# A change to a kernel

A Trainium2 kernel in Tile. Each change is traced through the code before it is run; then its result is given, and at the end why.

## The inputs

From the reference program:

~~~python
D_MODEL = 1024
BATCH = 1
SEQ = 1024
DEPTH = 2
MEM_LEN = 256
N_MIXERS = 3
HEAD_DIM = 64
N_MIX_HEADS = 12
MIX_WIDTH = N_MIX_HEADS * HEAD_DIM
N_MEM_HEADS = 4
MEM_WIDTH = N_MEM_HEADS * HEAD_DIM
OUT_WIDTH = MIX_WIDTH + MEM_WIDTH
Q_BLOCK = 128
MLA_Q_RANK = 256
MLA_KV_RANK = 128
MLA_NOPE_DIM = 64
MLA_ROPE_DIM = 32
MLA_QK_DIM = MLA_NOPE_DIM + MLA_ROPE_DIM
MLA_V_DIM = 64
ROPE_THETA = 10000.0
MOBA_BLOCK = 256
MOBA_TOPK = 3
D_FF = 2816
CONV_WIDTH = 3
EPS = 1e-6
POS_OFFSET_MAX = 1024
FOX_IN = 3 * MIX_WIDTH + N_MIX_HEADS + MEM_WIDTH
MLA_IN = MLA_Q_RANK + MLA_KV_RANK + MLA_ROPE_DIM + MEM_WIDTH
MOBA_IN = 3 * MIX_WIDTH + MEM_WIDTH
kernel_name = 'hybrid_fox_mla_moba_memxattn_convffn'
~~~

The reference program's inputs, by name, type and shape:

~~~text
x: float32 [1, 1024, 1024]
mem: float32 [1, 256, 1024]
positions: int32 [1, 1024]
norm_mix: float32 [2, 1024]
norm_ffn: float32 [2, 1024]
w_out: float32 [2, 1024, 1024]
mem_norm: float32 [1024]
w_mem_kv: float32 [1024, 512]
mem_q_gain: float32 [2, 64]
mem_k_gain: float32 [2, 64]
fox_w_in: float32 [1, 1024, 2572]
fox_b_f: float32 [1, 12]
fox_q_gain: float32 [1, 64]
fox_k_gain: float32 [1, 64]
mla_w_in: float32 [1, 1024, 672]
mla_qa_norm: float32 [1, 256]
mla_kva_norm: float32 [1, 128]
mla_w_q_up: float32 [1, 256, 1152]
mla_w_kv_up: float32 [1, 128, 1536]
mla_q_gain: float32 [1, 96]
mla_k_gain: float32 [1, 96]
moba_w_in: float32 [0, 1024, 2560]
moba_q_gain: float32 [0, 64]
moba_k_gain: float32 [0, 64]
ffn_w_up: float32 [2, 1024, 5632]
ffn_conv_w: float32 [2, 3, 5632]
ffn_conv_b: float32 [2, 5632]
ffn_w_down: float32 [2, 2816, 1024]
~~~

## The kernel

This version passes the check below. Parts that the changes do not touch are left out, as marked.

~~~python
from contextlib import ExitStack, nullcontext
import concourse.bass as bass
import concourse.tile as tile
from concourse import mybir
from concourse._compat import with_exitstack
F32 = mybir.dt.float32
F32R = mybir.dt.float32r
BF16 = mybir.dt.bfloat16
I32 = mybir.dt.int32
AF = mybir.ActivationFunctionType
OP = mybir.AluOpType
AX = mybir.AxisListType.X
# ... lines 13 to 62 left out
def hybrid_kernel(ctx: ExitStack, tc: tile.TileContext, A, out):
# ... lines 64 to 94 left out
    psum = ctx.enter_context(tc.tile_pool(name="psum", bufs=2, space=PSUM))
    def psS():
        return psum.tile([P, 1024], F32, name="psS", tag="S", bufs=2)
    def psO():
        return psum.tile([P, 512], F32, name="psO", tag="O", bufs=1)
    def psX():
        return psum.tile([P, 512], F32, name="psX", tag="X", bufs=3)
    ps_turn = [0]
    def psB():
        ps_turn[0] = (ps_turn[0] + 1) % 4
        return psX() if ps_turn[0] else psO()
# ... lines 106 to 159 left out
    def gains():
# ... lines 161 to 164 left out
        px = psX()
        transpose(px[:, 0:16], rows, ident[:16, :16])
        nc.vector.tensor_copy(g_cols, px[:, 0:16])
# ... lines 168 to 184 left out
    def sumsq(acc, src, n):
        junk = small.tile([P, 1024], BF16, name="junk", bufs=1)
        nc.scalar.activation(junk[:, :n], src, AF.Square, accum_out=acc)
# ... lines 188 to 211 left out
    def slot(name="slot", dt=F32):
        return pl.slots.tile([P, 1024], dt, name=name, tag="slot")
# ... lines 214 to 223 left out
    def attention(heads, leads, offset=0, bg=None, fill={}):
        def maxpass(h):
            mA = small.tile([P, 12], F32, name="mA")
            def chunk(segs, n, col):
                px = psX()
                width = segs[0][2]
                for qt, k0, nk, off, mc, mw in segs:
                    mm(px[:, off:off + nk], h.max_q(qt), h.max_k(k0, nk), True, True)
                    if mw:
                        mm(px[:, off + mc:off + mc + mw], idb, mQ[:, :mw], False, True)
                nc.vector.tensor_reduce(mA[:, col:col + n],
                                        px[:, :n * width].rearrange("p (a b) -> p a b", a=n), axis=AX, op=OP.max)
            def final():
                if len(h.max_chunks) > 4:
                    nc.vector.tensor_tensor(mA[:, 4:8], mA[:, 4:8], mA[:, 8:12], op=OP.max)
                px = psX()
                transpose(px[:8, :P], mA[:, 0:8], ident)
                row = small.tile([8, P], F32R, name="mrow")
                nc.vector.tensor_scalar(row, px[:8, :P], -1.0, None, op0=OP.mult)
# ... lines 243 to 273 left out
        def av_units(h, g, ph, plo):
            half, parts = h.groups[g]
            def hi(i):
                if i == 0 and (g == 0 or h.groups[g - 1][0] != half):
                    h.o[half] = psO()
# ... lines 279 to 293 left out
        def evacuate(h, half):
# ... lines 295 to 300 left out
            if half == 1:
                r, b = divmod(h.row, 2)
                nc.sync.dma_start(pl.sum[r][8 * b:8 * b + 8, :], h.oh[64:65, :])
                if b:
                    nc.sync.dma_start(pl.OT[r][64:128, :], h.oh[0:64, :])
                    later.append([LATER[0], lambda: norm1(r)])
                    later.append([LATER[1], lambda: norm2(r, 0)])
                    later.append([LATER[2], lambda: norm2(r, 1)])
# ... lines 309 to 317 left out
        def norm2(r, half):
            raw = pl.OT[r]
            hs = slice(half * 512, half * 512 + 512)
            px = psX()
            mm(px, sel4, pl.rows[r][:, hs], True, True)
            mul("v", raw[:, hs], raw[:, hs], px)
# ... lines 324 to 327 left out
        later, pend, los = [], [], []
        with tc.high_priority(offset=offset):
# ... lines 330 to 335 left out
        def tick():
            for a in list(later):
                a[0] -= 1
                if a[0] <= 0:
                    later.remove(a)
# ... lines 341 to 390 left out
        while len(later) > 3:
            tick()
        pin[0] = False
        return [a[1] for a in sorted(later, key=lambda a: a[0])]
# ... lines 395 to 408 left out
    def load_T(src, Th, Tl, tl0, tl1, gcol, n, half):
        px = psX()
        for i in range(4):
            transpose(px[:n, i * P:(i + 1) * P], src(half * 4 + i), ident)
        hs = slice(half * 512, half * 512 + 512)
        nc.scalar.activation(Th[0:n, hs], px[:n, :], AF.Identity, scale=gcol)
        nc.vector.scalar_tensor_tensor(Tl[tl0:tl1, hs], px[:n, :], gcol, Th[0:n, hs].bitcast(F32),
# ... lines 416 to 454 left out
    class MemHead(Head):
# ... lines 456 to 461 left out
        def prep(self):
# ... lines 463 to 475 left out
            def kt():
                g = gc(f"mem_k{self.L}", HD)
                px = psX()
                for t in range(2):
                    transpose(px[:64, t * P:(t + 1) * P], kmem[:, t, h * HD:(h + 1) * HD], ident)
                nc.scalar.activation(KA[0:64, :MEM], px[:64, :256], AF.Identity, scale=g)
                nc.vector.scalar_tensor_tensor(KB[64:128, :MEM], px[:64, :256], g, KA[0:64, :MEM].bitcast(F32),
# ... lines 483 to 527 left out
    def out_proj(L, load_x, after, rest, raws, new_w):
        for half in range(2):
# ... lines 530 to 544 left out
            def add(t, pb):
                nc.vector.tensor_tensor(X[t][:, hs], X[t][:, hs], pb, op=OP.add)
                if half == 1:
                    after(t)
# ... lines 549 to 562 left out
                    for i, (l, r) in enumerate(terms(order[-1:], t)):
                        mm(pbs[t], l, r, False, i == 2)
                    add(t, pbs[t])
                t0 = 4
            for t in range(t0, NT):
                pb = psB()
                mm3(pb, terms(order, t))
                add(t, pb)
    class FFN:
        PRODUCTS = {1: ("A11", "B11", "a"), 6: ("S2", "T2", "b"), 2: ("A12", "B21", "a"), 7: ("S3", "T3", "b"),
                    5: ("S1", "T1", "c"), 4: ("A22", "T4", "d"), 3: ("S4", "B22", "c")}
        FIRST = (1, 2, 6, 7, 4, 5, 3)
        ORDER = (1, 4, 6, 5, 7, 2, 3)
        LOOK = 5
        def __init__(self, L, side):
            self.L, self.side, self.other = L, side, "left" if side == "right" else "right"
            self.rp, self.fc = open_pool("f_raw", 3, side=side), open_pool("f_const", 1, side=side)
            self.cw = self.fc.tile([P, 4, 2 * NCH], F32, name="cw")
            self.raws, self.ops, self.sums, self.GW = {}, {}, {}, {}
            for c, j in ((0, 1), (0, 0), (1, 1)):
                self.load_up(c, j)
            self.x47, self.t1, self.t2, self.x03, self.hx = (open_pool(n, 1, side=side)
                                                             for n in ("x47", "f_T1", "f_T2", "x03", "f_gain"))
            for t in range(NT):
                X[t] = (self.x03 if t < 4 else self.x47).tile([P, D], F32, name=f"x{t}")
            self.T1, self.T2 = (p.tile([P, 4, 512], F32, name="f_T") for p in (self.t1, self.t2))
            self.gain = self.hx.tile([P, D], F32, name="f_gain")
            row_bcast(self.gain, A["norm_ffn"][L], D)
            self.norm = Norm(lambda t: X[t], self.gain)
        def ready(self, t):
            self.norm.stats(t)
            nc.sync.dma_start(xr_d[t * P:(t + 1) * P, :], X[t])
            self.norm.scale(t, X[t])
            if t >= 4:
                u = t - 4
                b12, b22 = X[t][:, 0:512], X[t][:, 512:1024]
                sub("v", self.T1[:, u], b12, X[u][:, 0:512])
                sub("v", self.T2[:, u], b22, self.T1[:, u])
                sub("p", b12, b22, b12)
        def load_up(self, c, j):
            raw = self.rp.tile([P, ND, P], F32, name="f_raw")
            col = j * DFF + c * P
            nc.sync.dma_start(raw, A["ffn_w_up"][self.L][:, col:col + P].rearrange("(c p) j -> p c j", p=P))
            self.raws[c, j] = raw
        def blocks(self, c):
            A1, A2 = (self.raws[c, j] for j in range(2))
            return {"A11": A1[:, 0:4], "A12": A1[:, 4:8], "A21": A2[:, 0:4], "A22": A2[:, 4:8]}
        def make_sums(self, c, *names):
            b = self.blocks(c)
            s = self.sums.setdefault(c, {})
            for n in names:
                s[n] = self.sp.tile([P, 4, P], F32, name=f"f_{n}")
            for n in names:
                if n == "S1":
                    nc.vector.tensor_tensor(s[n], b["A21"], b["A22"], op=OP.add)
                elif n == "S2":
                    sub("v", s[n], s["S1"], b["A11"])
                elif n == "S3":
                    sub("p", s[n], b["A11"], b["A21"])
                else:
                    sub("p", s[n], b["A12"], s["S2"])
        def make_op(self, c, k, le="p"):
            n = self.PRODUCTS[k][0]
            src = self.sums[c][n] if n[0] == "S" else self.blocks(c)[n]
            op = self.op.tile([P, 2, 4, P], F32R, name="f_op")
            split(op[:, 0], op[:, 1], src, "a", le)
            self.ops[c, k] = op
        def taps(self):
            L = self.L
            raw = self.cr.tile([P, S], F32, name="f_cv")[0:2 * NCH, 0:512].rearrange("p (a b) -> p a b", a=4)
            nc.scalar.dma_start(raw[:, 0:3, :], A["ffn_conv_w"][L].rearrange("k (c j) -> c k j", j=P))
            nc.scalar.dma_start(raw[:, 3, :], A["ffn_conv_b"][L].rearrange("(c j) -> c j", j=P))
            px = psB()
            for k in range(4):
                transpose(px[:, k * 44:(k + 1) * 44], raw[:, k, :], ident[:44, :44])
            copy("v", self.cw, px[:, :176].rearrange("p (a b) -> p a b", a=4))
        def block(self, name):
            src = {"B11": lambda t: X[t][:, 0:512], "B21": lambda t: X[t][:, 512:1024],
                   "T3": lambda t: X[t + 4][:, 0:512], "B22": lambda t: X[t + 4][:, 512:1024],
                   "T1": lambda t: self.T1[:, t], "T2": lambda t: self.T2[:, t], "T4": lambda t: self.T2[:, t]}[name]
# ... lines 643 to 665 stand in the diff
            self.begun.add(acc)
# ... lines 667 to 672 stand in the diff
            def add(o, x, y):
                nc.vector.tensor_tensor(o, x, y, op=OP.add)
            if k == 1:
                self.p1 = self.pu.tile([P, 512], F32, name="f_p1")
                copy("a", self.p1, acc["a"])
            elif k == 6:
                self.u2 = self.pu.tile([P, 512], F32, name="f_u2", bufs=1)
                add(self.u2, acc["b"], self.p1)
            elif k == 2:
                self.cg = self.cr.tile([P, S], F32, name="f_cg")
                copy("a", self.cg[:, head], acc["a"])
            elif k == 7:
                self.u3 = self.pu.tile([P, 512], F32, name="f_u3", bufs=1)
                add(self.u3, acc["b"], self.p1)
                self.cv = self.cr.tile([P, S], F32, name="f_cv")
            elif k == 3:
                add(self.cg[:, tail], acc["c"], self.u2)
            self.done.add(k)
            for need, o, x in (({7, 5}, tail, "c"), ({7, 4}, head, "d")):
                if k in need and self.done >= need:
                    add(self.cv[:, o], acc[x], self.u3)
            if k in (4, 5, 7) and self.done >= {4, 5, 7}:
                self.val = self.conv(c, 1, self.cv)
            if k == 3:
                gate = self.conv(c, 0, self.cg)
                mul("v", self.val, gate, self.val)
                self.g[c] = self.val
                self.acc, self.begun, self.done = {}, set(), set()
        def conv(self, c, j, src):
            ch, cw = j * NCH + c, self.cw
            v = self.cvp.tile([P, S], F32, name="f_v")
            nc.scalar.activation(v, src, AF.Identity, bias=cw[:, 3, ch:ch + 1], scale=cw[:, 2, ch:ch + 1])
            for k in (1, 2):
                nc.vector.scalar_tensor_tensor(v[:, k:], src[:, :S - k], cw[:, 2 - k, ch:ch + 1], v[:, k:],
                                               op0=OP.mult, op1=OP.add)
            if j == 0:
                nc.scalar.activation(v, v, AF.Silu)
            return v
        def store(self, c):
            nc.sync.dma_start(g_d[c * P:(c + 1) * P, :], self.g.pop(c))
        def look(self, n):
            if n >= len(self.seq):
                return
            c, k = self.seq[n]
            i = n - 7 * c
            if i == (0 if c else 2):
                self.make_sums(c, "S1", "S2")
            self.make_op(c, k)
            if i == 2:
                self.make_sums(c, "S3", "S4")
            if i == (3 if c else 4) and c + 1 < NCH:
                self.load_up(c + 1, 0)
            if i == 5 and c + 2 < NCH:
                self.load_up(c + 2, 1)
        def run(self, finish):
            self.hx.release()
            self.op, self.sp, self.pu, self.cr = (open_pool(n, b, side=self.other) for n, b in
                                                  (("f_op", 6), ("f_S", 1), ("f_pu", 2), ("f_cr", 1)))
            self.B, self.g, self.pools = {}, {}, []
            self.acc, self.begun, self.done = {}, set(), set()
            self.seq = [(c, k) for c in range(NCH) for k in (self.ORDER if c else self.FIRST)]
# ... lines 734 to 766 stand in the diff
                    self.load_down(0, 0, 0)
                    self.load_down(0, 1, 0)
                if n == len(self.seq) - 4:
                    p_end = tc.cur_priority
                    self.dlook(0)
                if n == len(self.seq) - 3:
                    self.dlook(1)
            for p in self.pools[::-1]:
                p.release()
            self.even, self.odd, self.op2 = (open_pool(n, b, side=self.other) for n, b in
                                             (("f_even", 1), ("f_odd", 1), ("f_op2", 4)))
            self.slots = [[pool.tile([P, S], F32, name=f"f_d{i}") for i in range(8)] for pool in (self.even, self.odd)]
            if self.side == "left":
                self.slots = [s[::-1] for s in self.slots]
            xp = open_pool("f_x", 1, side=self.side)
            for t in range(NT) if self.side == "right" else range(NT - 1, -1, -1):
                X[t] = xp.tile([P, D], F32, name=f"f_x{t}")
            urgent = lambda: tc.high_priority(offset=tc.cur_priority - p_end)
            with urgent():
                for n in range(2, len(self.blocks_of[0])):
                    dma = self.load_down(0, n, 0)
                with tc.issue_after(dma.ins):
                    for n in range(len(self.blocks_of[0])):
                        self.load_down(0, n, 1)
                    for t in range(NT):
                        dma = nc.sync.dma_start(X[t], xr_d[t * P:(t + 1) * P, :])
                self.dlook(2)
            self.behind(*self.seq[-1])
            with tc.issue_after(dma.ins):
                self.store(NCH - 1)
            self.slots[0] += [self.cr.tile([P, S], F32, name=n) for n in ("f_cv", "f_cg")]
            for n, (s, k, i) in enumerate(self.dseq):
                if (s, k, i) == (len(self.blocks_of) - 1, 3, 0):
                    self.p_tail = tc.cur_priority
                self.down(s, k, i, finish)
                if n:
                    with urgent() if n < 4 else nullcontext():
                        self.dlook(n + 2)
            pin[0] = False
            for p in (self.op2, self.odd, self.even, self.cr, self.pu, self.sp, self.op):
                p.release()
            self.xp = xp
        def close(self):
            for p in (self.xp, self.cvp, self.rp2, self.fc, self.rp):
                p.release()
        DOWN = {1: ("A11", "B11", 0, True, (0, 0)), 5: ("S1", "T1", 1, True, (1, 1)), 6: ("S2", "T2", 0, False, (0, 1)),
                3: ("S4", "B22", 1, False, (0, 1)), 7: ("S3", "T3", 0, False, (1, 1)), 2: ("A12", "B21", 1, True, (0, 0)),
                4: ("A22", "T4", 0, False, (1, 0))}
        BLOCKS = (4, 4, 3)
        TURN = (((None, None, None, None, 0, 1, 2, 3), (4, 5, 6, 7, 8, 9, 0, 1), (4, 5, 6, 7, 8, 9)),
                (range(8), range(8), range(2, 8)))
        DS = ((("S1", "p1a"), ("S2", "p1b"), ("S3", "u3"), ("S4", "u2")),) * 2 + ((("S1", "p1a"), ("S2", "u3"), ("S3", "S4")),)
        def plan_down(self):
            self.blocks_of, c = [], 0
            for n in self.BLOCKS:
                self.blocks_of.append([c + 2 * i for i in range(n)])
                c += 2 * n
            self.dseq = [(s, k, i) for s, cs in enumerate(self.blocks_of) for k in self.DOWN for i in range(len(cs))]
            self.dops, self.dT, self.D, self.dtiles = {}, {}, {}, {}
        def sum_tile(self, n):
            if n not in self.dtiles:
                self.dtiles[n] = (self.sp.tile([P, 4, P], F32, name="f_" + n).rearrange("p a b -> p (a b)") if n[0] == "S"
                                  else self.pu.tile([P, 512], F32, name="f_" + n[:2], bufs=2 if n[0] == "p" else 1))
            return self.dtiles[n]
        def load_down(self, s, i, odd):
            if s >= len(self.blocks_of) or not 0 <= i < len(self.blocks_of[s]):
                return
            c = self.blocks_of[s][i] + odd
            for j, src in enumerate((g_d, A["ffn_w_down"][self.L])):
                if c == 0 or c == 2:
                    pool = self.rp2 if c and j else self.rp
                    raw = pool.tile([P, ND, P], F32, name="f_raw").rearrange("p a b -> p (a b)")
                else:
                    raw = self.slots[odd][self.TURN[odd][s][2 * i + j]]
                dma = nc.sync.dma_start(raw, src[c * P:(c + 1) * P, :])
                self.D[s, i, odd, j] = raw
            return dma
        def operand(self, s, i, name, j):
            h0, h1 = slice(0, 512), slice(512, 1024)
            e, o = (self.D.get((s, i, odd, j)) for odd in range(2))
            if name in ("A11", "B11"):
                return e[:, h0]
            if name in ("A21", "B12", "S3", "T3"):
                return e[:, h1]
            if name in ("A12", "B21"):
                return o[:, h0]
            if name in ("A22", "B22"):
                return o[:, h1]
            return self.dT[s, i, j]
        def down_sums(self, s, k, i):
            g, w = ({n: self.operand(s, i, n, j) for n in names} if k != 1 else None
                    for j, names in enumerate((("A11", "A12", "A21", "A22"), ("B11", "B12", "B21", "B22"))))
# ... lines 859 to 862 left out
            if k == 5:
                nc.vector.tensor_tensor(S_, g["A21"], g["A22"], op=OP.add)
                sub("v", T_, w["B12"], w["B11"])
            elif k == 6:
                sub("v", S_, S_, g["A11"])
                sub("v", T_, w["B22"], T_)
            elif k == 3:
                sub("v", S_, g["A12"], S_)
            elif k == 7:
                sub("v", g["A21"], g["A11"], g["A21"])
                sub("v", w["B12"], w["B22"], w["B12"])
            elif k == 2:
                sub("v", T_, w["B21"], T_)
# ... lines 876 to 880 left out
                hl = (self.op if n < 6 or n % 5 < 3 else self.op2).tile([P, 2, 4, P], F32R, name="f_op").rearrange(
                    "p a b c -> p a (b c)")
# ... lines 883 to 894 left out
        def down(self, s, k, i, finish):
# ... lines 896 to 898 left out
            if k == 1 and i == 0:
                two = [psS(), psS()]
                sets = [[t[:, a * 512:a * 512 + 512] for t in two for a in range(2)], [psB() for a in range(4)]]
# ... lines 902 to 920 left out
    pl.slots = slots = open_pool("slots", 18)
# ... lines 922 to 929 left out
    def load_w(c, after=lambda d: None):
        W = []
        n = 256 if c == 6 else 396 if c == 0 else 384
        for d in range(ND):
            after(d)
# ... lines 935 to 955 left out
    def project(W, t):
        n = W[0][0].shape[1]
        pb = psB()
# ... lines 959 to 1074 left out
    def mem_q_norm(ssm, tiles, t0=0, n=NT, eng="pp"):
# ... lines 1076 to 1106 left out
    for p in (wp, wr, hp):
        p.release()
# ... lines 1109 to 1127 left out
    for p in (pl.p, pl.pf, vp, qkp, l0):
        p.release()
# ... lines 1130 to 1136 left out
    wp.release()
    raws.release()
    slots.release()
# ... lines 1140 to 1153 left out
        return tc.high_priority(offset=max(tc.cur_priority - p, 0))
# ... lines 1155 to 1165 left out
            raw = ffn.rp.tile([P, ND, P], F32, name="f_raw").rearrange("p a b -> p (a b)")[:, :N1 + N2]
# ... lines 1167 to 1179 left out
    pl.slots = slots = open_pool("slots1", 9, side="right")
# ... lines 1181 to 1220 left out
    class Group:
# ... lines 1222 to 1239 left out
        def project(self, u):
            wh, wl = self.w[:, 0], self.w[:, 1]
            t2 = slice(2 * u, 2 * u + 2)
            pq, pk = psX(), psX()
# ... lines 1244 to 1249 left out
            copy("a", self.q[:, t2].rearrange("p t h d -> p (t h d)"), pq[:, :384])
# ... lines 1251 to 1255 left out
            copy("a", self.k[:, t2, :, 0:64], kv[:, :, :, 0:64])
            copy("a", self.vh[:, t2, :, 0:64], kv[:, :, :, 64:128])
            sub("v", self.vl[:, t2], kv[:, :, :, 64:128], self.vh[:, t2, :, 0:64].bitcast(F32))
# ... lines 1259 to 1300 left out
    def project1(t, a, n):
        pb = psB()
# ... lines 1303 to 1311 left out
    def latents_T(t0):
        px = psS()
        for c, g in enumerate(("qa0", "qa1", "kva")):
            pc = px[:, c * 256:(c + 1) * 256]
            for i in range(2):
                transpose(pc[:, i * P:(i + 1) * P], lat[t0 + i][:, c * P:(c + 1) * P], ident)
        for c, g in enumerate(("qa0", "qa1", "kva")):
            pc = px[:, c * 256:(c + 1) * 256]
# ... lines 1320 to 1358 left out
    def swap():
# ... lines 1360 to 1362 left out
        for p in (w1, xtp, hp):
            p.release()
        pl.pf, pl.p, pl.nplo = open_pool("pf1", 2), open_pool("p1", 3), 3
        pl.pools = [open_pool("gB", 1), open_pool("vB", 2), open_pool("qkB", 1)]
        gpools.append(pl.pools[0])
        vpools.append(pl.pools[1])
        qk_set(pl.pools[2], 1)
# ... lines 1370 to 1374 left out
    at = {r: i for i, r in enumerate(ORDER)}
# ... lines 1376 to 1400 left out
    def turn_over():
        for p in (vpools[0], gpools[0], gw, tmp, lt):
            p.release()
# ... lines 1404 to 1419 left out
    for p in pl.pools[::-1] + [pl.p, pl.pf, qkA, l1]:
        p.release()
# ... lines 1422 to 1428 left out
    for p in (wB, wA, raws, op_, slots):
        p.release()
    ffn.run(lambda t: nc.sync.dma_start(out_d[t * P:(t + 1) * P, :], X[t]))
    ffn.close()
    for p in (dram, small, const):
        p.release()
# ... lines 1435 to 1455 left out
~~~

## The check

Each version is built for the chip and then run in the instruction-level simulator with its race detector on. The run must end, and the outputs must be finite and agree with the reference within bounds. A version can fail by a data race, a semaphore race, a deadlock, NaN or inf, wrong values, a read of memory that it has not written, or a refusal by the build. The simulator fills memory that was never written with NaN and refuses most reads of bytes that still belong to an earlier tile. Tile gives a tile its slot at its first write; tiles of one tag take their slots in the order in which the code first writes them, while other ready work may be reordered; a deadlock over slots is found when the kernel is built.

## Change 1, to the kernel above

~~~diff
--- before.py
+++ after.py
@@ -643,23 +643,24 @@
             pool = open_pool("f_" + name, 1, side=self.other)
             self.pools.append(pool)
             B = self.B[name] = pool.tile([P, 2, 4, 512], F32R, name="f_" + name)
-            for t in range(4):
-                px = psB()
+            def piece(t):
+                px = psX()
                 for d in range(4):
                     transpose(px[:, d * P:(d + 1) * P], src(t)[:, d * P:(d + 1) * P], ident)
                 px = px.rearrange("p (d i) -> p d i", d=4)
                 hi, lo = (B[:, i, :, t * P:(t + 1) * P] for i in range(2))
                 copy("a", hi, px)
                 sub("v", lo, px, hi.bitcast(F32))
+            return [lambda t=t: piece(t) for t in range(4)]
         def bank(self, acc):
             if acc not in self.acc:
                 if acc in "ac":
-                    self.acc[acc] = psB()
+                    self.acc[acc] = psB() if self.g else psO()
                 else:
                     ab = psS()
                     self.acc.update(b=ab[:, 0:512], d=ab[:, 512:1024])
             return self.acc[acc]
-        def product(self, c, k):
+        def product(self, c, k, between=()):
             n, b, acc = self.PRODUCTS[k]
             op, B, o = self.ops.pop((c, k)), self.B[b], self.bank(acc)
             fresh = acc not in self.begun
@@ -667,6 +668,8 @@
             for d in range(4):
                 for i, (x, y) in enumerate(((0, 0), (0, 1), (1, 0))):
                     mm(o, op[:, x, d], B[:, y, d], fresh and d == 0 and i == 0, d == 3 and i == 2)
+                for f in between[d:d + 1]:
+                    f()
         def behind(self, c, k):
             acc = self.acc
             tail, head = slice(512, 1024), slice(0, 512)
@@ -734,33 +737,30 @@
             self.plan_down()
             pin[0] = True
             self.look(0)
-            self.block("B11")
+            for f in self.block("B11"):
+                f()
             self.taps()
             self.look(1)
-            self.block("B21")
             self.look(2)
             def negated_T4():
                 for u in range(4):
                     sub("pv"[u % 2], self.T2[:, u], X[u][:, 512:1024], self.T2[:, u])
                 self.x03.release()
-            def last_block():
-                self.block("B22")
+            def last_pools():
                 self.x47.release()
                 self.rp2, self.cvp = (open_pool(n, b, side=self.side) for n, b in (("f_raw4", 1), ("f_v", 3)))
-            first = [(lambda: self.block("T2"), lambda: self.look(3)),
-                     (negated_T4, lambda: self.block("T3"), lambda: self.look(4)),
-                     (lambda: self.block("T4"), self.t2.release, lambda: self.look(5), lambda: self.look(6)),
-                     (lambda: self.block("T1"), self.t1.release, lambda: self.look(7)),
-                     (last_block, lambda: self.look(8)),
-                     (lambda: self.look(9), lambda: self.look(10)),
-                     (lambda: self.look(11),)]
+            blocks = ("B21", "T2", "T3", "T4", "T1", "B22")
+            after = {1: negated_T4, 3: self.t2.release, 4: self.t1.release, 5: last_pools}
+            looks = ((3,), (4,), (5, 6), (7,), (8,), (9, 10), (11,))
             for n, (c, k) in enumerate(self.seq):
-                self.product(c, k)
+                self.product(c, k, self.block(blocks[n]) if n < len(blocks) else ())
+                if n in after:
+                    after[n]()
                 if n == len(self.seq) - 1:
                     break
                 self.behind(c, k)
-                for f in first[n] if n < 7 else (lambda: self.look(n + self.LOOK),):
-                    f()
+                for m in looks[n] if n < 7 else (n + self.LOOK,):
+                    self.look(m)
                 if c and n - 7 * c == 2:
                     self.store(c - 1)
                 if n == len(self.seq) - 6:
~~~

### Trace

1. The diff, hunk by hunk.
- `block`: the four-trip loop becomes `piece(t)`. Its PSUM tile comes from `psX()` rather than `psB()`, and four closures are returned.
- `bank`: accumulators "a" and "c" take `psB() if self.g else psO()`.
- `product`: gains `between`, calling one closure after each group of three matmuls.
- `run`: only B11 is built before the loop. B21, T2, T3, T4, T1 and B22 are built inside products 0 to 5. `after` holds the negation and pool releases, and `looks` holds the operand preparation.

2. PSUM budget. Tag S has 2 slots of [P,1024] F32, so 4 banks. O has 1 bank and X has 3. The total is 8, unchanged. `psB()` cycles X, X, X, O through `ps_turn`.

3. Is each B block written before its product? `FIRST = (1, 2, 6, 7, 4, 5, 3)` needs B11, B21, T2, T3, T4, T1, B22. Product 0 uses B11, which `for f in self.block("B11"): f()` finishes. Product 0 carries B21, product 1 T2, product 2 T3, product 3 T4, product 4 T1 and product 5 B22. Each product's four d trips call `between[0:1]` to `between[3:4]`, so all four pieces are traced before the next product. `for t in range(4)` with `t=t` binds the index. This closes.

4. Is T2 negated too early? The T2 pieces read `self.T2[:, t]` inside product 1. `after[1]`, `negated_T4`, follows that product. T4 reads the same tile in product 3, after the negation. B21 reads `X[t][:, 512:1024]` in product 0, before `self.x03.release()`. Closed by `after = {1: negated_T4, ...}`.

5. Pool stack on `self.side`. The opening order was x47, t1, t2, x03, hx. The releases are hx at entry, x03 after n=1, t2 after n=3, t1 after n=4 and x47 after n=5. That is the reverse order. T3 and B22 read x47 tiles in products 2 and 5, before its release. B blocks go on `self.other`, one pool each, in the same relative order. The T3 pool now opens after x03's release, as before.

6. Is `self.cvp` open before its first use? `last_pools` moves to n=5. The first `conv` is traced when `self.done >= {4, 5, 7}`, which is `behind(0,5)` at n=5. `after[n]()` stands before `self.behind(c, k)`, so the pool exists. The `looks` tuple (3), (4), (5,6), (7), (8), (9,10), (11) gives the former numbers, so each op is made before its `pop`.

7. Can a transpose inside an open group damage it? A piece writes an X bank, while the open group is in O ("a", "c") or S ("b", "d"). The Trainium skill's PSUM page limits the clearing by `first_mm` to the bank and quadrants written, and these banks differ. No flags are lost.

8. Chunk 0 and the single O slot. "a" is taken by `psO()` at n=0 and used by products 1 and 2. Its last reader is `copy("a", self.cg[:, head], acc["a"])` at n=1. "c" is taken at n=5 by `psO()`, after that reader. Its last reader is `add(self.cg[:, tail], acc["c"], self.u2)` at n=6. The lifetimes do not overlap. The tap tile from `psB()` is read into `self.cw` before product 0 in code order, so even if it is O it gets freed.

9. Chunk 1: what is `self.g`? At n=6 `self.g[c] = self.val` leaves {0}. At n=7 (k=1) `bank("a")` sees a nonempty dict and calls `psB()`. n=8 is k=4 (S slot), n=9 is k=6 (same S slot). After n=9, `if c and n - 7 * c == 2: self.store(c - 1)` runs, and `store` does `self.g.pop(c)`. The dict is now empty.

10. n=10 is k=5, by `ORDER = (1, 4, 6, 5, 7, 2, 3)`. `bank("c")` finds `self.g` empty and calls `psO()`, although chunk 0 is long past. The test does not mean "first chunk". "a" is still open, since its second product k=2 is n=12 and its last reader is in `behind(1,2)`.

11. Does "a" ever sit in O then? During the chunk loop pieces use `psX()` and "c" uses `psO()`, so from chunk 1 on `ps_turn` moves by exactly one per chunk. `NCH` is 2816/128 = 22, which agrees with the 44 rows in `taps`, so chunks 1 to 21 make 21 consecutive calls. Whatever the starting turn, one of chunks 1 to 4 gets `ps_turn` = 0 and puts "a" in O; every fourth chunk after it does too. A middle trip with turn 0 therefore has "a" in O from 7c to 7c+5 while "c" asks for O at 7c+3. In the last chunk, c=21, "c" also asks for O. Before the change "a" and "c" took two successive turns, so at most one was O.

12. Does that make a cycle? The first matmul of product 5 needs the O slot. The slot is freed only after product 2 and its copy. Product 2 stands after product 5 in code. If TensorE work may pass a waiting first write, products 7 and 2 could go first: the op of 7c+5 is written by look(7c+5), and `f_op` has 6 slots, so it does not itself wait for product 5's op. `cg` has its own tag and the earlier chunk's tile can be freed. Freely reordered, the knot could loosen.

13. What limits reordering? `pin[0] = True` is set at the start of `run` and cleared only near its end, so it covers this whole loop. The lines in which `mm` consults it are left out. If it keeps TensorE instructions in code order, then product 5 waits for O, O waits for product 2's copy, and product 2 waits behind product 5. That is a closed cycle found at build. The printed lines do not settle the flag's effect, so the cycle is conditional on it.

14. Remaining place: the down phase takes four consecutive `psB()`, which gives three X and one O from any start, and `two = [psS(), psS()]`. These fit once the last chunk's accumulators are released.

15. Weighing. Data flow, block order, pool stack and flags close. The one fault is the shared O slot, met in every fourth chunk because `store` empties the dict that `bank` tests. It asks for two live tiles in a one-slot tag, with the first write of the later one ahead of the earlier one's last reader in code. It yields no wrong values or race, only an endless wait unless product 2 may overtake product 5. The forecast is a slot deadlock at build, with doubt left by the unseen use of `pin`.

Verdict before the run: it deadlocks (chance of passing: 35 in 100).

### Result

The version deadlocked.

~~~text
DeadlockException: Deadlock detected!
Tile f_S1_7639 (needed by I-7641, InstTensorTensor from kernel.py::617) is waiting for a slot of tag 'f_S1' (without tag= or offset=, a tile's tag is its name) of pool 'f_S' (bufs=1); all of that tag's slots are held by f_S1_7496.
Tile psO_7504 (needed by I-7505, InstMatmult from kernel.py::84) is waiting for a slot of tag 'O' of pool 'psum' (bufs=1); all of that tag's slots are held by psO_7446.
Tile f_op_7541 (needed by I-7542, InstTensorCopy from kernel.py::70) is waiting for a slot of tag 'f_op' (without tag= or offset=, a tile's tag is its name) of pool 'f_op' (bufs=6); all of that tag's slots are held by f_op_7419, f_op_7443, f_op_7461, f_op_7479, f_op_7500, f_op_7517.
Tile f_raw_7607 (needed by I-7608, InstDMACopy from kernel.py::605) is waiting for a slot of tag 'f_raw' (without tag= or offset=, a tile's tag is its name) of pool 'f_raw' (bufs=3); all of that tag's slots are held by f_raw_7422, f_raw_7464, f_raw_7565.
Tile f_S3_7687 (needed by I-7689, InstTensorTensor from kernel.py::76) is waiting for a slot of tag 'f_S3' (without tag= or offset=, a tile's tag is its name) of pool 'f_S' (bufs=1); all of that tag's slots are held by f_S3_7544.
If the tiles on a line above must be live at the same time, raise bufs= for their tag or give some of them another tag.
  line 1452, in kernel: with _tile.TileContext(nc, schedule_with_timeline_sim=True) as tc:
~~~

## Trying a fix

Steps 9 to 13 found it: `psO_7504`, awaited by matmul I-7505, is "c"; `psO_7446`, which holds tag 'O', is "a". `store` had emptied `self.g`. The `f_S1`, `f_op`, `f_raw` and `f_S3` lines follow from the stall. The repair must test the chunk number.

~~~diff
--- before.py
+++ after.py
@@ -653,8 +653,8 @@
                 sub("v", lo, px, hi.bitcast(F32))
             return [lambda t=t: piece(t) for t in range(4)]
-        def bank(self, acc):
+        def bank(self, c, acc):
             if acc not in self.acc:
                 if acc in "ac":
-                    self.acc[acc] = psB() if self.g else psO()
+                    self.acc[acc] = psB() if c else psO()
                 else:
                     ab = psS()
@@ -663,5 +663,5 @@
         def product(self, c, k, between=()):
             n, b, acc = self.PRODUCTS[k]
-            op, B, o = self.ops.pop((c, k)), self.B[b], self.bank(acc)
+            op, B, o = self.ops.pop((c, k)), self.B[b], self.bank(c, acc)
             fresh = acc not in self.begun
             self.begun.add(acc)
~~~

From chunk 1 on, "a" and "c" take successive turns of `psB()`, so at most one of them sits in O. Chunk 0 keeps O for both, one after the other, and the pieces keep the three X slots. The turn entering the first FFN's down phase shifts by two from the version before the change, but four consecutive calls still give three X and one O. A fault hidden behind the first stall is the remaining risk, and a small one. Chance of passing: 88 in 100.

The patched version passed the check.

The run confirms that choosing by `c` removes the deadlock and that no second fault stood behind it for the check; the patched version was not run on a chip. It cures the fault. Nothing of the change is given up: the pieces still run between the matmul groups, and chunk 0 still uses `psO()`. That the four other waits followed from the stall is borne out, since nothing else was edited. The repair did not have to test the chunk number, as the try says it must: any condition that holds at both allocations of every later chunk would restore `psB()` for both.

## Why change 1 failed

The rule, from the message, is that a tag with one slot cannot hold two tiles live together when the release of the first cannot come before the first write of the second. Before the change both accumulators of a later chunk took `psB()` in consecutive turns, so at most one of them was in O. A test of the chunk number stays constant through a chunk and restores that.

On a chip. The build stops while the instructions are being ordered, so no program exists and nothing reaches a chip.

The trace in hindsight. The forecast before the first run was right, and steps 9 to 11 decided it; they hold. Steps 12 and 13 left open whether product 2 could overtake product 5, and the suggestion that `pin` forbids it rested on left-out lines. The message settles that no overtaking happened, but not that `pin` is the reason. Which chunk stopped is not printed. The run of the patched version bears out the pool order, block order and down phase that steps 3 to 8 and 14 closed.

To carry over. When a change chooses a tile's tag by testing a container, list every insertion and removal between the allocations that use the test. Then check that two tiles live together can never both land in a tag with one slot.
